# A change to a kernel

A Trainium2 kernel in Tile. Each change is traced through the code before it is run; then its result is given, and at the end why.

## The inputs

From the reference program:

~~~python
D_MODEL = 1024
BATCH = 1
SEQ = 1024
DEPTH = 2
GRID_W = 64
CTX_LEN = 256
HEAD_DIM = 64
ATTN_HEADS = 8
ATTN_KV_HEADS = 2
ATTN_GROUP = ATTN_HEADS // ATTN_KV_HEADS
ATTN_WIDTH = ATTN_HEADS * HEAD_DIM
KV_WIDTH = ATTN_KV_HEADS * HEAD_DIM
ATTN_SCALE = HEAD_DIM ** -0.5
Q_BLOCK = 128
ROPE_THETA = 10000.0
HYENA_WIDTH = 256
HYENA_ORDER = 2
SHORT_CONV = 3
FILTER_BANDS = 16
FILTER_EMB = 1 + 2 * FILTER_BANDS
FILTER_HIDDEN = 64
HYENA_TARGET = 1e-2
HYENA_FAST_DECAY_PCT = 0.3
HYENA_SLOW_DECAY_PCT = 1.5
HYENA_MIN_DECAY = math.log(HYENA_TARGET) / HYENA_SLOW_DECAY_PCT
HYENA_MAX_DECAY = math.log(HYENA_TARGET) / HYENA_FAST_DECAY_PCT
GLA_HEADS = 4
GLA_DK = 32
GLA_DV = 64
GLA_K_WIDTH = GLA_HEADS * GLA_DK
GLA_V_WIDTH = GLA_HEADS * GLA_DV
GLA_GATE_RANK = 16
GLA_GATE_TAU = 16.0
GLA_CHUNK = 64
MIX_WIDTH = ATTN_WIDTH + HYENA_WIDTH + GLA_V_WIDTH
FFN_HIDDEN = -(-8 * D_MODEL // (3 * 256)) * 256
N_MOD = 6
NORM_EPS = 1e-6
IN_WIDTH = sum(IN_SPLITS)
~~~

The reference program's inputs, by name, type and shape:

~~~text
x: float32 [1, 1024, 1024]
c: float32 [1, 1024]
ctx: float32 [1, 256, 1024]
c_ctx: float32 [1024]
ada_w: float32 [2, 1024, 6144]
ada_b: float32 [2, 6144]
norm1_g: float32 [2, 1024]
w_in: float32 [2, 1024, 2336]
q_norm_g: float32 [2, 64]
k_norm_g: float32 [2, 64]
hy_conv_w: float32 [2, 3, 768]
hy_conv_b: float32 [2, 768]
filt_w1: float32 [2, 33, 64]
filt_b1: float32 [2, 64]
filt_w2: float32 [2, 64, 64]
filt_b2: float32 [2, 64]
filt_w3: float32 [2, 64, 1024]
filt_freq: float32 [2, 64]
hy_bias: float32 [2, 2, 256]
gla_gate_w: float32 [2, 2, 16, 128]
gla_gate_b: float32 [2, 2, 128]
out_norm_g: float32 [2, 1024]
w_out: float32 [2, 1024, 1024]
norm2_g: float32 [2, 1024]
ffn_w1: float32 [2, 1024, 2816]
ffn_w3: float32 [2, 1024, 2816]
ffn_w2: float32 [2, 2816, 1024]
final_norm_g: float32 [1024]
~~~

## The kernel

This version passes the check below. Parts that the changes do not touch are left out, as marked.

~~~python
import math
from contextlib import ExitStack
import numpy as np
import concourse.bass as bass
import concourse.tile as tile
from concourse import mybir
F32 = mybir.dt.float32
F32R = mybir.dt.float32r
BF16 = mybir.dt.bfloat16
U32 = mybir.dt.uint32
AF = mybir.ActivationFunctionType
ALU = mybir.AluOpType
AX = mybir.AxisListType
P = 128
D = 1024
KC = D // P
NLAT, NCTX = 1024, 256
NTOK = NLAT + NCTX
BLK = [(0, 512), (512, 512), (1024, 256)]
DEPTH = 2
HID = 2816
NHC = HID // P
EPS = 1e-6
TWO_PI = 2.0 * math.pi
MAGIC = 1.5 * 2.0 ** 23
C_Q, C_K, C_V, C_HY, C_GQ, C_GK, C_GV, C_GR, C_GF = 0, 512, 640, 768, 1536, 1664, 1792, 2048, 2304
R_ADAB, R_N1, R_N2, R_CW, R_CB, R_HB, R_GB, R_ON, R_END = 0, 48, 56, 64, 82, 88, 92, 94, 102
def _round12(a):
    b = np.asarray(a, np.float32).view(np.uint32).astype(np.uint64)
    b = (b + 0x7FF + ((b >> 12) & 1)) & ~np.uint64(0xFFF)
    return b.astype(np.uint32).view(np.float32)
def _hilo(m):
    m = np.asarray(m, np.float64)
    hi = _round12(m.astype(np.float32))
    lo = _round12((m - hi).astype(np.float32))
    return hi, lo
def _pk(m):
    t, k = m.shape
    return np.stack([x.reshape(t // P, P, k).transpose(1, 0, 2).reshape(P, -1) for x in _hilo(m)])
def _consts():
# ... lines 41 to 58 left out
    c["c_hb"] = hb.reshape(P, 256)
    def half(L):
        k, s = np.arange(L // 2), np.arange(L // 2)
        return np.cos(np.pi * (2 * k[None] + 1) * (2 * s[:, None] + 1) / (2 * L))
# ... lines 63 to 92 left out
OFF = {}
# ... lines 94 to 97 left out
DFT_W = _o
class Builder:
    def __init__(self, tc, A, out, dbg=None):
        self.tc, self.nc, self.A, self.out = tc, tc.nc, A, out
        self.dbg = dbg or {}
        self.uid = 0
        self.epoch = None
    def nm(self, s):
        self.uid += 1
        return f"{s}_{self.uid}"
    def dump(self, name, ap):
        if name in self.dbg:
            self.nc.sync.dma_start(out=self.dbg[name], in_=ap)
    def pool(self, name, bufs=1, **kw):
        return self.tc.tile_pool(name=self.nm(name), bufs=bufs, **kw)
    def t(self, pool, shape, dt, tag, bufs=None):
        kw = {} if bufs is None else {"bufs": bufs}
        return pool.tile(shape, dt, name=self.nm(tag), tag=tag, **kw)
    def ps(self, role=None):
        role = self.role if role is None else role
        if role is None:
            role = self.cyc[self.nps % len(self.cyc)]
            self.nps += 1
        return self.psum.tile([P, 512], F32, name=self.nm("ps"), tag=f"ps{role}", bufs=2)
    def act_table(self, name):
        if self.epoch is not None:
            self.epoch.__exit__(None, None, None)
        ins = self.nc.scalar.preload_act_table_set(name)
        self.tc.keep_in_program_order(ins)
        self.epoch = self.tc.issue_after(getattr(ins, "ins", ins))
        self.epoch.__enter__()
    def mm(self, out, w, x, start, stop):
        self.nc.tensor.matmul(out, w, x, start=start, stop=stop)
    def mm3(self, out, w, x, start, stop):
        self.mm(out, w[0], x[0], start, False)
        self.mm(out, w[0], x[1], False, False)
        self.mm(out, w[1], x[0], False, stop)
    def tr(self, out, in_, n=P):
        self.nc.tensor.transpose(out, in_, self.ident[:n, :n])
    def lo(self, eng, out, x, hi):
        eng.tensor_tensor(out=out, in0=x, in1=hi.bitcast(F32), op=ALU.subtract)
    def rsqrt(self, pool, v, n, tag, eps=None):
# ... lines 140 to 151 left out
    def setup(self, es):
        nc, tc, A = self.nc, self.tc, self.A
        self.role, self.nps, self.cyc = None, 0, (0, 1, 2, 3)
        self.psum = es.enter_context(tc.tile_pool(name="psum", bufs=8, space=bass.MemoryType.PSUM))
        self.const = es.enter_context(tc.tile_pool(name="const", bufs=1, side="right"))
        self.dram = es.enter_context(tc.tile_pool(name="dram", bufs=1, space=bass.MemoryType.DRAM))
# ... lines 158 to 162 left out
        self.sel = self.t(cp, [P, 2, 2], F32, "sel")
# ... lines 164 to 192 left out
        self.sp_d = [self.t(d, [2, 2, P, 9, 256], F32, f"sp_d{l}") for l in range(DEPTH)]
        self.spc_d = self.t(d, [2, 2, P, 3, 256], F32, "spc_d")
        self.f2_d = self.t(d, [2, 64, NTOK], F32, "f2_d")
    def vectors(self, vp):
        nc, A = self.nc, self.A
        for srcs in ((("c", None, 8), ("c_ctx", None, 8), ("filt_b1", None, 1), ("filt_b2", None, 1), ("filt_freq", None, 1),
# ... lines 199 to 202 left out
            at, r = {}, 0
            for n, dst, cnt in srcs:
                cnt *= 1 if dst is None else DEPTH
                ds = " ".join("abc"[:len(A[n].shape)])
                flat = A[n].rearrange(f"{ds} -> ({ds})") if len(A[n].shape) > 1 else A[n]
                nc.sync.dma_start(out=raw[r:r + cnt], in_=flat.rearrange("(c p) -> c p", p=P))
                at[n] = r
# ... lines 210 to 212 left out
            if "c" in at:
                nc.scalar.activation(self.silc.rearrange("p k w -> p w k"), ps[:, 0:16].rearrange("p (w k) -> p w k", w=2), AF.Silu)
                nc.vector.tensor_copy(self.fvec, ps[:, 16:19])
                nc.vector.tensor_scalar_mul(self.fng, ps[:, at["final_norm_g"]:at["final_norm_g"] + 8], -0.5)
            for n, dst, cnt in srcs:
                if dst is not None:
                    o = ps[:, at[n]:at[n] + 2 * cnt].rearrange("p (l c) -> p l c", l=2)
                    nc.vector.tensor_scalar_mul(self.vecs[:, :, dst:dst + cnt], o, -0.5 if n == "out_norm_g" else 1.0)
    def ada_mod(self, l, part, c0, rows, ps):
        nc = self.nc
        m0, n = c0 // P, rows.shape[1] // P
        for m in range(n):
            self.tr(ps[:, 2 * m:2 * m + 2], rows[:, m * P:(m + 1) * P], 2)
        r = R_ADAB + part * 8 + m0
        b = self.vec[l][:, r:r + n].unsqueeze(2).to_broadcast([P, n, 2])
        nc.vector.tensor_tensor(out=self.mod[l][:, part * 8 + m0:part * 8 + m0 + n, :],
                                in0=ps[:, :2 * n].rearrange("p (a b) -> p a b", b=2), in1=b, op=ALU.add)
    def ada_pe(self, l, part, wp):
        nc = self.nc
        ps = [self.ps(), self.ps()]
        for k in range(KC):
            raw = self.t(wp, [P, D], F32, "ada", 3)
            nc.sync.dma_start(out=raw, in_=self.A["ada_w"][l, k * P:(k + 1) * P, part * D:(part + 1) * D])
            for i in range(2):
                self.mm(ps[i][:2], self.silc[:, k, :], raw[:, i * 512:(i + 1) * 512], k == 0, k == KC - 1)
        for i in range(2):
            rows = self.t(wp, [2, 512], F32, "adar", 1)
            nc.scalar.copy(rows, ps[i][:2])
            self.ada_mod(l, part, i * 512, rows, ps[i])
    def ada_dve(self, l, part, half, wp):
        nc = self.nc
        acc = self.t(wp, [P, 2, 512], F32, "adaacc", 1)
        c0 = half * 512
        for k in range(KC):
            raw = self.t(wp, [P, 512], F32, "adv", 2)
            nc.sync.dma_start(out=raw, in_=self.A["ada_w"][l, k * P:(k + 1) * P, part * D + c0:part * D + c0 + 512])
            for w in range(2):
                s = self.silc[:, k, w:w + 1]
                if k == 0:
                    nc.vector.tensor_scalar(out=acc[:, w], in0=raw, scalar1=s, scalar2=None, op0=ALU.mult)
                else:
                    nc.vector.scalar_tensor_tensor(out=acc[:, w], in0=raw, scalar=s, in1=acc[:, w], op0=ALU.mult, op1=ALU.add)
        ps = self.ps()
        for w in range(2):
            self.mm(ps[:2], self.sel[:, w], acc[:, w], w == 0, w == 1)
        rows = self.t(wp, [2, 512], F32, "adar", 1)
        nc.scalar.copy(rows, ps[:2])
        self.ada_mod(l, part, c0, rows, ps)
    def norm_scale(self, l, which):
        nc = self.nc
        sc = self.mod[l][:, (1 if which == 1 else 4) * 8:(1 if which == 1 else 4) * 8 + 8, :]
        g = self.vec[l][:, (R_N1 if which == 1 else R_N2):(R_N1 if which == 1 else R_N2) + 8]
        a = self.t(self.const, [P, 8, 2], F32, f"nsc{l}{which}")
        nc.vector.tensor_scalar(out=a, in0=sc, scalar1=-0.5, scalar2=-0.5, op0=ALU.mult, op1=ALU.add)
        nc.vector.tensor_tensor(out=a, in0=a, in1=g.unsqueeze(2).to_broadcast([P, 8, 2]), op=ALU.mult)
        return a
    def inv_rms(self, h, n, tp):
        nc = self.nc
        acc = self.t(tp, [P, 512], F32, "nacc", 1)[:, :n]
        for k in range(KC):
            if k == 0:
                nc.scalar.activation(acc, h[:, k, :], AF.Square)
            else:
                sq = self.t(tp, [P, 512], F32, "nsq", 2)[:, :n]
                nc.scalar.activation(sq, h[:, k, :], AF.Square)
                nc.vector.tensor_tensor(out=acc, in0=acc, in1=sq, op=ALU.add)
        ps = self.ps()[:, :n]
        self.mm(ps, self.onesd, acc, True, True)
        return self.rsqrt(tp, ps, n, "nr", EPS)
    def norm_u(self, h, u, n, scale, shift, tp):
        nc = self.nc
        r = self.inv_rms(h, n, tp)
        for k in range(KC):
            x = self.t(tp, [P, 512], F32, "nx", 2)[:, :n]
            nc.vector.scalar_tensor_tensor(out=x, in0=h[:, k, :], scalar=scale[:, k:k + 1], in1=r, op0=ALU.mult, op1=ALU.mult)
            nc.scalar.activation(u[:, 0, k, :], x, AF.Identity, bias=shift[:, k:k + 1])
            nc.vector.scalar_tensor_tensor(out=u[:, 1, k, :], in0=x, scalar=shift[:, k:k + 1], in1=u[:, 0, k, :].bitcast(F32),
                                           op0=ALU.add, op1=ALU.subtract)
    def load_w(self, wp, src, n, lo_eng=None, bufs=None):
        nc = self.nc
        raw = self.t(wp, [P, KC, P], F32, "raw")
        nc.sync.dma_start(out=raw[:, :, :n], in_=src.rearrange("(k p) c -> p k c", p=P))
        hl = self.t(wp, [P, 2, KC, P], F32R, "hl", bufs)
        self.split(raw[:, :, :n], hl[:, 0, :, :n], hl[:, 1, :, :n], lo_eng)
        return hl
    def split(self, raw, hi, lo, lo_eng=None):
        self.nc.scalar.copy(hi, raw)
        self.lo(lo_eng or self.nc.gpsimd, lo, raw, hi)
    def load_h(self, hp, xp):
        nc, A = self.nc, self.A
        self.h = [self.t(hp, [P, KC, n], F32, f"h{b}") for b, (o, n) in enumerate(BLK)]
        def load(tci):
            src = A["x"][0, tci * P:(tci + 1) * P] if tci < 8 else A["ctx"][0, (tci - 8) * P:(tci - 7) * P]
            x = self.t(xp, [P, D], F32, "x", 3)
            nc.sync.dma_start(out=x, in_=src)
            return x
        xs = [load(tci) for tci in range(3)]
        yield
        for tci in range(10):
            x = xs.pop(0) if xs else load(tci)
            b, o = min(tci // 4, 2), (tci % 4) * P
            for g in range(2):
                ps = self.ps()
                for k in range(4):
                    self.tr(ps[:, k * P:(k + 1) * P], x[:, (4 * g + k) * P:(4 * g + k + 1) * P])
                nc.scalar.copy(self.h[b][:, 4 * g:4 * g + 4, o:o + P], ps.rearrange("p (k t) -> p k t", t=P))
    def sin_arg(self, pool, ps, b, fr, n):
        nc = self.nc
# ... lines 321 to 328 left out
        for c in (c1, c2, c3):
            nc.vector.scalar_tensor_tensor(out=a, in0=k, scalar=-c, in1=a, op0=ALU.mult, op1=ALU.add)
        nc.vector.tensor_scalar(out=a, in0=a, scalar1=3.1415925, scalar2=-3.1415925, op0=ALU.min, op1=ALU.max)
        o = self.t(pool, [P, 512], F32, "nr", 2)[:, :n]
        nc.scalar.activation(o, a, AF.Sin)
        return o
    def filter_mlp(self, fp, tp):
        nc, A = self.nc, self.A
        w1 = self.t(fp, [33, P], F32, "fw1")
        w2 = self.t(fp, [P, P], F32, "fw2")
        zs = self.t(fp, [33, NTOK], F32, "fz")
        vb = self.fvec
        nc.gpsimd.memset(w2, 0.0)
# ... lines 342 to 347 left out
        for o, m in BLK:
            z = zs[:, o:o + m]
            ps = self.ps()[:, :m]
            self.mm(ps, w1, z, True, True)
            h1 = self.sin_arg(tp, ps, vb[:, 0:1], vb[:, 2:3], m)
            ps = self.ps()[:, :m]
            self.mm(ps, w2, h1, True, True)
            h2 = self.sin_arg(tp, ps, vb[:, 1:2], vb[:, 2:3], m)
            nc.sync.dma_start(out=self.f2_d.rearrange("l p t -> (l p) t")[:, o:o + m], in_=h2)
    def load_dft(self, hp):
        dft = self.t(hp, [P, 2, DFT_W], F32R, "dft", 1)
        for s in range(2):
            self.nc.gpsimd.dma_start(out=dft[:, s], in_=self.A["c_dft"][s])
        return dft
    def filter_body(self, l, kind, fp, dft):
        nc, A = self.nc, self.A
        lat = kind == "l"
        self.nsg = {512: 3, 256: 4, "my": 5}
        n, t0 = (NLAT, 0) if lat else (NCTX, NLAT)
        dst = self.sp_d[l] if lat else self.spc_d
        def pg():
            return self.t(fp, [P, 1024], F32, "pg", 5)
        X1 = self.t(fp, [P, NLAT], F32R, "X1", 1)
        X2 = self.t(fp, [64, NLAT], F32R, "X2", 1)
        raw = pg()
        for i in range(2):
            nc.sync.dma_start(out=raw[64 * i:64 * i + 64, :n], in_=self.f2_d[l][:, t0:t0 + n])
        nc.scalar.copy(X1[:, :n], raw[:, :n])
        self.lo(nc.vector, X2[:, :n], raw[0:64, :n], X1[0:64, :n])
        yield
        for order in range(2):
            W1 = self.t(fp, [P, 512], F32R, "W1", 1)
            wr = self.t(fp, [P, 512], F32, "sg512", self.nsg[512])
            for i in range(2):
                nc.sync.dma_start(out=wr[64 * i:64 * i + 64], in_=A["filt_w3"][l][:, order * 512:order * 512 + 512])
            nc.scalar.copy(W1, wr)
            self.lo(nc.vector, W1[64:P], wr[64:P], W1[64:P])
            for hf in range(2):
                win = pg()
                nc.sync.dma_start(out=win[:, :n], in_=A["c_w" + kind].rearrange("p (a t) -> p a t", a=2)[:, hf])
                hs = []
                for pn in range(2):
                    c0 = pn * 256 + hf * P
                    h = pg()
                    for o in range(0, n, 512):
                        m = min(512, n - o)
                        ps = self.ps()[:, :m]
                        self.mm(ps, W1[:, c0:c0 + P], X1[:, o:o + m], True, False)
                        self.mm(ps, W1[0:64, c0:c0 + P], X2[:, o:o + m], False, True)
                        nc.vector.tensor_tensor(out=h[:, o:o + m], in0=ps, in1=win[:, o:o + m], op=ALU.mult)
                    hs.append(h)
                hp, hn = hs
                hd, hc = pg()[:, :n], pg()[:, :n]
                rev = hn[:, :n][:, ::-1][:, 0:n - 1]
                nc.scalar.copy(hd[:, 0:1], hp[:, 0:1])
                nc.scalar.copy(hc[:, 0:1], hp[:, 0:1])
                nc.vector.tensor_tensor(out=hd[:, 1:n], in0=hp[:, 1:n], in1=rev, op=ALU.subtract)
                nc.gpsimd.tensor_tensor(out=hc[:, 1:n], in0=hp[:, 1:n], in1=rev, op=ALU.add)
                s, q = hc, 0
                for L, cyc in [(L, False) for L in (1024, 512, 256) if L <= n] + [(256, True)]:
                    if cyc:
                        d = s
                    elif L == n:
                        d = hd
                    else:
                        d, s = self.halves(s, L, fp)
                    nk = L // 256
                    sp = self.t(fp, [P, 4, 256], F32, "spo", 1)
                    r = self.rot[:, 14:19] if cyc else None
                    for k, ps in enumerate(self.forward(d, L, cyc, dft, fp)):
                        pv = ps.rearrange("p (a c) -> p a c", a=2)
                        t = self.t(fp, [P, 2, P], F32, "t1", 2)
                        if cyc:
                            cc, ss = r[:, 0:1], r[:, 1:2]
                            t4 = self.t(fp, [P, P], F32, "t4", 1)
                            nc.scalar.activation(t4, pv[:, 1], AF.Copy, scale=r[:, 4:5])
                            nc.vector.scalar_tensor_tensor(out=sp[:, 1, 0:P], in0=pv[:, 0], scalar=r[:, 3:4], in1=t4,
                                                           op0=ALU.mult, op1=ALU.add)
                            cs = r[:, 2:3]
# ... lines 427 to 430 left out
                        nc.scalar.activation(t, pv[:, ::-1], AF.Copy, scale=ss)
                        nc.vector.scalar_tensor_tensor(out=sp[:, k, 0:P], in0=pv[:, 0], scalar=cc, in1=t[:, 0],
                                                       op0=ALU.mult, op1=ALU.add)
                        nc.vector.scalar_tensor_tensor(out=sp[:, k, P:256], in0=pv[:, 1], scalar=cs, in1=t[:, 1],
                                                       op0=ALU.mult, op1=ALU.subtract)
                    out = dst[order, hf]
                    nc.sync.dma_start(out=out[:, q:q + nk], in_=sp[:, :nk])
                    if cyc:
                        nc.sync.dma_start(out=out[:, q + 1, 0:P], in_=sp[:, 1, 0:P])
                    q += nk
                yield
    def start(self, hp, sp, tp):
        x = self.load_h(hp, sp)
        next(x)
        mlp = self.filter_mlp(sp, tp)
        next(mlp)
        self.vectors(sp)
        for _ in mlp:
            pass
        self.act_table("natural_log_exp_and_others")
        for _ in x:
            pass
        self.ada_pe(0, 1, sp)
        for i in range(2):
            self.ada_dve(0, 0, i, sp)
    def phase1(self, l):
        nc, A = self.nc, self.A
        last = l == DEPTH - 1
        W = A["w_in"][l]
        with ExitStack() as es:
            u = []
            up = es.enter_context(self.pool("u", reuse_waits="tile"))
            wc = self.pool("w1a", 2, side="right" if l == 0 else "left", reuse_waits="tile")
            wp = wc.__enter__()
            if l == 0:
                hp = self.hpool.__enter__()
            with ExitStack() as st:
# ... lines 468 to 473 left out
                for b, (o, n) in enumerate(BLK):
                    w = 0 if b < 2 else 1
                    u.append(self.t(up, [P, 2, KC, n], F32R, f"u{b}"))
                    self.norm_u(self.h[b], u[b], n, a[:, :, w], self.mod[l][:, 0:8, w], tp)
                    if not (last and b == 2):
                        for k in range(KC):
                            nc.sync.dma_start(out=self.h_d[k][:, o:o + n], in_=self.h[b][:, k, :])
            self.hpool.__exit__(None, None, None)
            if l == 0:
                fc = self.pool("filt", reuse_waits="tile")
                fp = fc.__enter__()
                self.cyc = (0, 1)
                dft = self.load_dft(fp)
                for kind in "lc":
                    for _ in self.filter_body(0, kind, fp, dft):
                        pass
                self.cyc = (2, 3)
            tpc = self.pool("t1", 2, side="right" if l == 0 else "left", reuse_waits="tile")
            tp = tpc.__enter__()
            def fm(wp, c0, blocks, evict, n=P):
                hl = self.load_w(wp, W[:, c0:c0 + n], n)
                for b in blocks:
                    ps = self.ps()[:n, :BLK[b][1]]
                    for k in range(KC):
                        self.mm3(ps, (hl[:, 0, k, :n], hl[:, 1, k, :n]), (u[b][:, 0, k, :], u[b][:, 1, k, :]), k == 0, k == KC - 1)
                    evict(b, ps)
            allb = [0, 1, 2]
            latb = [0, 1] if last else allb
            v = self.vec[l]
            for m in range(6):
                x = self.t(tp, [P, NTOK + 4], F32, "cx")
                for c in (0, NLAT + 1, NLAT + 2, NTOK + 3):
                    nc.vector.memset(x[:, c:c + 1], 0.0)
                pos = [1, 513, NLAT + 3]
                def ev(b, ps, x=x):
                    nc.scalar.copy(x[:, pos[b]:pos[b] + BLK[b][1]], ps)
                fm(wp, C_HY + m * P, latb, ev)
                y = self.t(tp, [P, NTOK], F32, "cy", 1)
                for s0, d0, n in ((0, 0, NLAT), (NLAT + 2, NLAT, NCTX))[:1 if last else 2]:
                    yy = y[:, d0:d0 + n]
                    nc.vector.tensor_scalar(out=yy, in0=x[:, s0:s0 + n], scalar1=v[:, R_CW + m:R_CW + m + 1],
# ... lines 515 to 525 left out
            self.kvp = self.pool("kvp", 1, side="right", reuse_waits="tile")
            kvp = self.kvp.__enter__()
            self.kraw = self.t(kvp, [P, 10, P], F32, "kraw")
            self.vraw = self.t(kvp, [P, 10, P], F32, "vraw")
            self.gsc = self.t(kvp, [P, 2, 3, 10], F32, "gsc")
            wp = es.enter_context(self.pool("w1", 2, reuse_waits="tile"))
            with self.pool("t1g", 2, reuse_waits="tile") as tp:
                self.gla_prep(l, last, W, wp, tp, fm, u, allb, latb)
            with self.pool("t1q", 2, reuse_waits="tile") as tp, self.pool("adaw", 1, reuse_waits="tile") as awp:
                if l == 0:
                    for i in range(2):
                        self.ada_dve(0, 2, i, awp)
                self.qkv(l, last, W, wp, tp, u)
    def load_tm(self, wp, srcs):
        nc = self.nc
        hl = self.t(wp, [P, 2, KC, 288], F32R, "tm")
        o = 0
        for s in srcs:
            n = s.shape[1]
            for c in range(0, n, P):
                m = min(P, n - c)
                raw = self.t(wp, [P, KC, P], F32, "raw")
                nc.sync.dma_start(out=raw[:, :, :m], in_=s[:, c:c + m].rearrange("(k p) c -> p k c", p=P))
                self.split(raw[:, :, :m], hl[:, 0, :, o:o + m], hl[:, 1, :, o:o + m])
                o += m
        return hl, o
    def tm(self, u, hl, n, tci):
        b, o = min(tci // 4, 2), (tci % 4) * P
        ps = self.ps()[:, :n]
        for k in range(KC):
            x = (u[b][:, 0, k, o:o + P], u[b][:, 1, k, o:o + P])
            self.mm(ps, x[0], hl[:, 0, k, :n], k == 0, False)
            self.mm(ps, x[0], hl[:, 1, k, :n], False, False)
            self.mm(ps, x[1], hl[:, 0, k, :n], False, k == KC - 1)
        return ps
    def log_sigmoid(self, tp, out, ps, n, b=None):
        nc = self.nc
        e = self.t(tp, [P, 512], F32, "ge")[:, :n]
        nc.scalar.activation(e, ps, AF.Abs, bias=0.0 if b is None else b)
        nc.scalar.activation(e, e, AF.Exp, scale=-1.0)
        nc.scalar.activation(e, e, AF.Ln, bias=1.0)
        if b is None:
            nc.vector.scalar_tensor_tensor(out=out, in0=ps, scalar=0.0, in1=e, op0=ALU.min, op1=ALU.subtract)
        else:
            m = self.t(tp, [P, 512], F32, "gm")[:, :n]
            nc.vector.tensor_scalar(out=m, in0=ps, scalar1=b, scalar2=0.0, op0=ALU.add, op1=ALU.min)
            nc.vector.tensor_tensor(out=out, in0=m, in1=e, op=ALU.subtract)
    def gla_prep(self, l, last, W, wp, tp, fm, u, allb, latb):
# ... lines 574 to 577 left out
        for tci in range(10):
            ps = self.tm(u, hl, n, tci)
            g = self.t(tp, [P, 256], F32, "gv")
            nc.scalar.copy(g, ps[:, :256])
            nc.sync.dma_start(out=self.gv_d[:, tci], in_=g)
            nc.vector.tensor_copy(lrt[:, tci], ps[:, 256:288])
# ... lines 584 to 597 left out
        def evq(b, ps):
            nc.scalar.activation(q[:, BLK[b][0]:BLK[b][0] + BLK[b][1]], ps, AF.Copy, scale=32.0 ** -0.5)
        def evk(b, ps):
            nc.scalar.copy(k[:, BLK[b][0]:BLK[b][0] + BLK[b][1]], ps)
# ... lines 602 to 604 left out
            def evr(b, ps, m=m):
                o, n = BLK[b]
                g = self.t(tp, [P, 512], F32, "gr")[:, :n]
                self.log_sigmoid(tp, g, ps, n)
                nc.scalar.activation(g, g, AF.Exp)
                nc.vector.tensor_tensor(out=g, in0=ps, in1=g, op=ALU.mult)
                nc.sync.dma_start(out=self.gr_d[m][:, o:o + n], in_=g)
# ... lines 612 to 616 left out
        for d in range(2):
            la = self.t(tp, [P, NTOK], F32, "t5", 3)
            for o, n in BLK:
                ps = self.ps()[:, :n]
                self.mm(ps, gw[:, d], lr[:, o:o + n], True, True)
                self.log_sigmoid(tp, la[:, o:o + n], ps, n, v[:, R_GB + d:R_GB + d + 1])
            G = self.t(tp, [P, NTOK], F32, "t5", 3)
            if d == 0:
                nc.vector.tensor_tensor_scan(out=G, data0=rst[:, 0:NTOK], data1=la, initial=0.0, op0=ALU.mult, op1=ALU.add)
            else:
                nc.vector.tensor_tensor_scan(out=G[:, ::-1], data0=rst[:, 1:NTOK + 1][:, ::-1], data1=la[:, ::-1], initial=0.0,
                                             op0=ALU.mult, op1=ALU.add)
            G3 = G.rearrange("p (c t) -> p c t", t=P)
# ... lines 630 to 638 left out
            nc.vector.tensor_copy(cc, c[:, :, 0])
            nc.vector.tensor_tensor(out=G3, in0=G3, in1=cc.unsqueeze(2).to_broadcast([P, 10, P]), op=ALU.subtract)
            E = self.t(tp, [P, NTOK], F32, "t5", 3)
            nc.scalar.activation(E, G, AF.Exp, scale=1.0 / 16)
            nc.scalar.activation(G, G, AF.Exp, scale=-1.0 / 16)
            nc.gpsimd.tensor_tensor(out=E, in0=E, in1=q, op=ALU.mult)
            nc.gpsimd.tensor_tensor(out=G, in0=G, in1=k, op=ALU.mult)
            nc.sync.dma_start(out=self.gq_d[d], in_=E)
            nc.sync.dma_start(out=self.gk_d[d], in_=G)
    def qkv(self, l, last, W, wp, tp, u):
        nc, A = self.nc, self.A
        rope = self.t(tp, [P, 8, 2, 64], F32, "rope", 1)
        nc.sync.dma_start(out=rope, in_=A["c_rope"].rearrange("p (c s f) -> p c s f", c=8, s=2))
        tabs = []
        for nm in ("q_norm_g", "k_norm_g"):
            g = self.t(tp, [P, 64], F32, "g" + nm, 1)
            nc.sync.dma_start(out=g, in_=A[nm][l].unsqueeze(0).to_broadcast([P, 64]))
            tb = self.t(tp, [P, 2, 8, 64], F32, "tab" + nm, 1)
            nc.vector.tensor_tensor(out=tb[:, 0], in0=rope[:, :, 0], in1=g.unsqueeze(1).to_broadcast([P, 8, 64]), op=ALU.mult)
            gs = g.rearrange("p (h f) -> p h f", h=2)[:, ::-1, :].unsqueeze(1).to_broadcast([P, 8, 2, 32])
            nc.vector.tensor_tensor(out=tb[:, 1].rearrange("p c (h f) -> p c h f", h=2),
                                    in0=rope[:, :, 1].rearrange("p c (h f) -> p c h f", h=2), in1=gs, op=ALU.mult)
            tabs.append((g, tb))
        mh = self.t(tp, [P, 1], F32, "mh", 1)
        nc.vector.memset(mh, -0.5)
        def heads(ps, nh, which, tci, out, scale):
            g, tb = tabs[which]
            n = nh * 64
            p3 = ps.rearrange("p (h f) -> p h f", f=64)
            sq = self.t(tp, [P, 256], F32, "hsq")[:, :n]
            nc.scalar.activation(sq, ps, AF.Square)
            ss = self.t(tp, [P, 4], F32, "hss")[:, :nh]
            nc.vector.tensor_reduce(out=ss, in_=sq.rearrange("p (h f) -> p h f", f=64), op=ALU.add, axis=AX.X)
            k = 1.0 / scale ** 2
            nc.vector.tensor_scalar(out=ss, in0=ss, scalar1=k / 64, scalar2=EPS * k, op0=ALU.mult, op1=ALU.add)
            nc.gpsimd.tensor_tensor(out=ss, in0=ss, in1=mh.to_broadcast([P, nh]), op=ALU.pow)
            x = self.t(tp, [P, 256], F32, "hx")[:, :n].rearrange("p (h f) -> p h f", f=64)
            nc.vector.tensor_tensor(out=x, in0=p3, in1=ss.unsqueeze(2).to_broadcast([P, nh, 64]), op=ALU.mult)
            if tci >= 8:
                nc.vector.tensor_tensor(out=out, in0=x, in1=g.unsqueeze(1).to_broadcast([P, nh, 64]), op=ALU.mult)
                return
            y = self.t(tp, [P, 256], F32, "hy")[:, :n].rearrange("p (h f) -> p h f", f=64)
            sw = x.rearrange("p h (s f) -> p h s f", s=2)[:, :, ::-1, :]
            nc.gpsimd.tensor_tensor(out=y.rearrange("p h (s f) -> p h s f", s=2), in0=sw,
                                    in1=tb[:, 1, tci].rearrange("p (s f) -> p s f", s=2).unsqueeze(1).to_broadcast([P, nh, 2, 32]),
                                    op=ALU.mult)
            nc.vector.tensor_tensor(out=x, in0=x, in1=tb[:, 0, tci].unsqueeze(1).to_broadcast([P, nh, 64]), op=ALU.mult)
            nc.vector.tensor_tensor(out=out, in0=x, in1=y, op=ALU.add)
        hl, n = self.load_tm(wp, [W[:, C_K:C_K + 256]])
        for tci in range(10):
            ps = self.tm(u, hl, n, tci)
            nc.scalar.copy(self.vraw[:, tci], ps[:, P:2 * P])
            heads(ps[:, :P], 2, 1, tci, self.kraw[:, tci].rearrange("p (h f) -> p h f", f=64), 1.0)
        for half in range(2):
            hl, n = self.load_tm(wp, [W[:, C_Q + half * 256:C_Q + half * 256 + 256]])
            for tci in range(8 if last else 10):
                ps = self.tm(u, hl, n, tci)
                o = self.t(tp, [P, 4, 64], F32, "ho")
                heads(ps, 4, 0, tci, o, 0.125)
                for h in range(4):
                    nc.sync.dma_start(out=self.q_d[half * 4 + h][:, tci], in_=o[:, h])
    def headnorm(self, tp, o, chunk, b0, n, l, v=None, gate=None):
        nc = self.nc
        if v is None:
            sq = self.t(tp, [P, 512], F32, "hn")[:, :n]
            nc.scalar.activation(sq, o, AF.Square)
            v = self.ps()[:, :n]
            self.mm(v, self.blk, sq, True, True)
            r = self.rsqrt(tp, v, n, "hr", EPS)
        else:
# ... lines 709 to 714 left out
    def attn_kv(self, ap, kvh):
        nc = self.nc
        K1 = self.t(ap, [P, NTOK], F32R, "K1")
        K2 = self.t(ap, [65, NTOK], F32R, "K2")
        kd = self.t(ap, [P, 10, 2, 64], F32, "kd", 1)
        src = self.kraw[:, :, kvh * 64:kvh * 64 + 64]
# ... lines 721 to 723 left out
        for b, (o, n) in enumerate(BLK):
# ... lines 725 to 727 left out
            hi = self.t(ap, [P, 512], F32, "khi", 1)[:, :n]
            nc.scalar.copy(K1[:, o:o + n], ps)
            nc.scalar.copy(K2[0:64, o:o + n], ps[0:64])
            nc.vector.tensor_copy(hi[64:P], K1[64:P, o:o + n].bitcast(F32))
            nc.vector.tensor_tensor(out=K1[64:P, o:o + n], in0=ps[64:P], in1=hi[64:P], op=ALU.subtract)
        V = []
        for j in range(2):
            t = self.t(ap, [P, 10, P], F32, f"V{j}")
            nc.scalar.copy(t[:, :, 64 * j:64 * j + 64], self.vraw[:, :, kvh * 64:kvh * 64 + 64])
            nc.gpsimd.memset(t[:, :, 64 - 64 * j:P - 64 * j], 1.0)
            V.append(t)
        return K1, K2, V
    def attn_q(self, last, ap, h, ops, b):
# ... lines 741 to 743 left out
        nt, c0 = n // P, o // P
# ... lines 745 to 749 left out
        Z = self.zt[self.nz % 3]
        self.nz += 1
        mx = self.t(ap, [P, 4, 3], F32, "mx", 2)
        ps = self.ps(0)[:, :n]
# ... lines 754 to 764 left out
        ps = self.ps(0)[:, :n]
# ... lines 766 to 769 left out
    def attn_o(self, ap, h, ops, b, Q, ot, v):
# ... lines 771 to 775 left out
        X = self.ps(2)[:, :n]
# ... lines 777 to 788 left out
    def attention(self, l, last, ap, np_):
# ... lines 790 to 795 left out
        for kvh in range(2):
            ops = self.attn_kv(ap, kvh)
            yield
            for pr in range(2):
                for b in blks:
# ... lines 801 to 803 left out
                    Q = [self.attn_q(last, ap, h0 + j, ops, b) for j in range(2)]
# ... lines 805 to 808 left out
                    yield
    def hyena(self, l, last, hp, np_, dft):
        nc = self.nc
        self.nsg = {512: 5, 256: 6, "my": 8}
        jobs = [("l", NLAT, 0)] + ([] if last else [("c", NCTX, NLAT)])
        for kind, n, t0 in jobs:
# ... lines 815 to 823 left out
    def sig(self, hp, L):
        if L == 1024:
            return self.t(hp, [P, 1024], F32, "pg", 5)
        return self.t(hp, [P, L], F32, f"sg{L}", self.nsg[L])
    def halves(self, s, L, hp):
        nc = self.nc
        d, c = self.sig(hp, L), self.sig(hp, L)
        nc.vector.tensor_tensor(out=d, in0=s[:, 0:L], in1=s[:, L:2 * L], op=ALU.subtract)
        nc.gpsimd.tensor_tensor(out=c, in0=s[:, 0:L], in1=s[:, L:2 * L], op=ALU.add)
        return d, c
    def mat(self, dft, nm, i, c0, w, cols):
        o = OFF[nm] + i * w + c0
        return dft[:, 0, o:o + cols], dft[:, 1, o:o + cols]
    def forward(self, d, L, cyc, dft, hp):
        nc = self.nc
        h = L // 2
# ... lines 840 to 856 left out
        for k in range(nk):
# ... lines 858 to 865 left out
            yield ps
    def hyena_conv(self, l, kind, n, t0, order, hf, z, dft, hp):
        nc = self.nc
        spec = (self.sp_d[l] if kind == "l" else self.spc_d)[order, hf]
# ... lines 870 to 932 left out
    def gla(self, l, last, gp, np_):
# ... lines 934 to 947 left out
        for d in range(2):
            order = [8, 9] + list(range(8)) if d == 0 else [9, 8] + list(range(7, -1, -1))
            S = None
            for i, c in enumerate(order):
# ... lines 952 to 963 left out
                if S is None:
                    S = kv
                else:
# ... lines 967 to 969 left out
                    S = S2
# ... lines 971 to 1014 left out
    def phase2(self, l):
        last = l == DEPTH - 1
        with ExitStack() as es:
            ap = es.enter_context(self.pool("attn", reuse_waits="tile"))
            np_ = es.enter_context(self.pool("hn", 2, reuse_waits="tile"))
            dp = self.pool("dft", 1, reuse_waits="tile")
            dft = self.load_dft(dp.__enter__())
            at = self.attention(l, last, ap, np_)
            def step(g):
                self.role = 3
                r = next(g, "end")
                self.role = None
                return r
            step(at)
            with self.pool("hy", 1, reuse_waits="tile") as hp:
                hy = self.hyena(l, last, hp, np_, dft)
                done = False
                while not done:
                    step(at)
                    done = step(hy) == "end"
            if not last:
                with self.pool("filt", 1, reuse_waits="tile") as fp:
                    f = self.filter_body(l + 1, "l", fp, dft)
                    step(f)
                    done = False
                    while not done:
                        step(at)
                        done = step(f) == "end"
            dp.__exit__(None, None, None)
            with self.pool("gla", 1, reuse_waits="tile") as gp:
                gl = self.gla(l, last, gp, np_)
                while True:
                    a = step(at)
                    g = step(gl)
                    if a == "end" and g == "end":
                        break
        self.kvp.__exit__(None, None, None)
    def phase3(self, l):
        nc, A = self.nc, self.A
        last = l == DEPTH - 1
        blks = [0, 1] if last else [0, 1, 2]
        self.hpool = self.pool("h", 1, side="right")
        hp = self.hpool.__enter__()
# ... lines 1058 to 1062 left out
        with ExitStack() as es:
# ... lines 1064 to 1066 left out
            ws = []
            for m in range(8):
                raw = self.t(wp, [P, KC, P], F32, "raw")
                nc.sync.dma_start(out=raw, in_=A["w_out"][l][:, m * P:(m + 1) * P].rearrange("(k p) c -> p k c", p=P))
                hl = self.t(wo, [P, 2, KC, P], F32R, "wo")
                self.split(raw, hl[:, 0], hl[:, 1])
                ws.append(hl)
            if l == 0:
                awp = es.enter_context(self.pool("adaw", 1))
                for part in (3, 4, 5):
                    for i in range(2):
                        self.ada_dve(0, part, i, awp)
            for b in blks:
                o, n = BLK[b]
                w = 0 if b < 2 else 1
                ys = []
                for k in range(KC):
                    raw = self.t(yp, [P, 512], F32, "yr", 3)[:, :n]
                    nc.sync.dma_start(out=raw, in_=self.y_d[k][:, o:o + n])
                    y = self.t(yp, [P, 2, 512], F32R, "y", 10)
                    self.split(raw, y[:, 0, :n], y[:, 1, :n], nc.vector)
                    ys.append(y)
                for m in range(8):
                    ps = self.ps()[:, :n]
                    for k in range(KC):
                        self.mm3(ps, (ws[m][:, 0, k], ws[m][:, 1, k]), (ys[k][:, 0, :n], ys[k][:, 1, :n]), k == 0, k == KC - 1)
                    h = self.h[b][:, m, :]
                    nc.vector.scalar_tensor_tensor(out=h, in0=ps, scalar=self.mod[l][:, 16 + m, w:w + 1], in1=h,
                                                   op0=ALU.mult, op1=ALU.add)
    def phase4(self, l):
        nc, A = self.nc, self.A
        last = l == DEPTH - 1
        blks = [0, 1] if last else [0, 1, 2]
        with ExitStack() as es:
            up = es.enter_context(self.pool("u2"))
            u = {b: self.t(up, [P, 2, KC, BLK[b][1]], F32R, f"u{b}") for b in blks}
            a = self.norm_scale(l, 2)
            with self.pool("n2", 2) as tp:
                for b in blks:
                    w = 0 if b < 2 else 1
                    self.norm_u(self.h[b], u[b], BLK[b][1], a[:, :, w], self.mod[l][:, 24:32, w], tp)
            self.act_table("silu_and_others")
            wp = es.enter_context(self.pool("w4", 2, reuse_waits="tile"))
            gp = es.enter_context(self.pool("g", 2, reuse_waits="tile"))
            nt = NLAT if last else NTOK
            ada = [] if last else [(p, i) for p in range(6) for i in range(2)]
            awp = None if last else es.enter_context(self.pool("adaw", 1, reuse_waits="tile"))
            for m0 in range(0, NHC, 2):
                gs, w2s = [], []
                for m in range(m0, m0 + 2):
                    c = slice(m * P, (m + 1) * P)
                    g = self.t(gp, [P, 2, nt], F32R, "g")
                    w1 = self.load_w(wp, A["ffn_w1"][l][:, c], P, bufs=3)
                    w3 = self.load_w(wp, A["ffn_w3"][l][:, c], P, bufs=3)
                    raw = self.t(wp, [P, KC, P], F32, "raw")
                    nc.sync.dma_start(out=raw.rearrange("p a b -> p (a b)"), in_=A["ffn_w2"][l][c, :])
                    w2 = self.t(wp, [P, 2, KC, P], F32R, "w2")
                    self.split(raw, w2[:, 0], w2[:, 1])
                    for b in blks:
                        o, n = BLK[b]
                        p1, p3 = self.ps()[:, :n], self.ps()[:, :n]
                        for ps, wt in ((p1, w1), (p3, w3)):
                            for k in range(KC):
                                self.mm3(ps, (wt[:, 0, k], wt[:, 1, k]), (u[b][:, 0, k], u[b][:, 1, k]), k == 0, k == KC - 1)
                        s = self.t(gp, [P, 512], F32, "s", 2)[:, :n]
                        nc.scalar.activation(s, p1, AF.Silu)
                        nc.vector.tensor_tensor(out=s, in0=p3, in1=s, op=ALU.mult)
                        nc.scalar.copy(g[:, 0, o:o + n], s)
                        self.lo(nc.vector, g[:, 1, o:o + n], s, g[:, 0, o:o + n])
                    gs.append(g)
                    w2s.append(w2)
                for b in blks:
                    o, n = BLK[b]
                    w = 0 if b < 2 else 1
                    for k in range(KC):
                        ps = self.ps()[:, :n]
                        for i in range(2):
                            self.mm3(ps, (w2s[i][:, 0, k], w2s[i][:, 1, k]), (gs[i][:, 0, o:o + n], gs[i][:, 1, o:o + n]),
                                     i == 0, i == 1)
                        h = self.h[b][:, k, :]
                        nc.vector.scalar_tensor_tensor(out=h, in0=ps, scalar=self.mod[l][:, 40 + k, w:w + 1], in1=h,
                                                       op0=ALU.mult, op1=ALU.add)
                for _ in range(2 if m0 == 0 else 1):
                    if ada:
                        self.ada_dve(l + 1, *ada.pop(0), awp)
    def finish(self):
        nc = self.nc
        with self.pool("fin", 2) as tp:
            for b in range(2):
                o, n = BLK[b]
                r = self.inv_rms(self.h[b], n, tp)
                for k in range(KC):
                    h = self.h[b][:, k, :]
                    nc.vector.scalar_tensor_tensor(out=h, in0=h, scalar=self.fng[:, k:k + 1], in1=r, op0=ALU.mult, op1=ALU.mult)
                for j in range(n // P):
                    ot = self.t(tp, [P, D], F32, "ot")
                    for g in range(2):
                        ps = self.ps()
                        for k in range(4):
                            self.tr(ps[:, k * P:(k + 1) * P], self.h[b][:, 4 * g + k, j * P:(j + 1) * P])
                        nc.scalar.copy(ot[:, g * 512:(g + 1) * 512], ps)
                    nc.sync.dma_start(out=self.out[0, o + j * P:o + (j + 1) * P], in_=ot)
        self.hpool.__exit__(None, None, None)
    def build(self):
        with ExitStack() as es:
# ... lines 1172 to 1179 left out
            self.act_table("natural_log_exp_and_others")
            self.finish()
            self.epoch.__exit__(None, None, None)
_INS = ["x", "c", "ctx", "c_ctx", "ada_w", "ada_b", "norm1_g", "w_in", "q_norm_g", "k_norm_g", "hy_conv_w", "hy_conv_b",
        "filt_w1", "filt_b1", "filt_w2", "filt_b2", "filt_w3", "filt_freq", "hy_bias", "gla_gate_w", "gla_gate_b",
        "out_norm_g", "w_out", "norm2_g", "ffn_w1", "ffn_w3", "ffn_w2", "final_norm_g"]
def kernel(**inputs):
    import concourse.bacc as bacc
    from concourse.bass_utils import run_bass_kernel_spmd
    nc = bacc.Bacc("TRN2", target_bir_lowering=False, num_devices=1)
    arrays, A = {}, {}
    data = {n: np.ascontiguousarray(inputs[n]) for n in _INS}
    data.update({n: np.ascontiguousarray(a) for n, a in _consts().items()})
    for n, a in data.items():
        arrays[f"in_{n}"] = a
        A[n] = nc.dram_tensor(f"in_{n}", a.shape, mybir.dt.from_np(a.dtype), kind="ExternalInput").ap()
    out = nc.dram_tensor("out_0", (1, NLAT, D), F32, kind="ExternalOutput").ap()
# ... lines 1197 to 1201 left out
~~~

## The check

Each version is built for the chip and then run in the instruction-level simulator with its race detector on. The run must end, and the outputs must be finite and agree with the reference within bounds. A version can fail by a data race, a semaphore race, a deadlock, NaN or inf, wrong values, a read of memory that it has not written, or a refusal by the build. The simulator fills memory that was never written with NaN and refuses most reads of bytes that still belong to an earlier tile. Tile gives a tile its slot at its first write; tiles of one tag take their slots in the order in which the code first writes them, while other ready work may be reordered; a deadlock over slots is found when the kernel is built.

## Change 1, to the kernel above

~~~diff
--- before.py
+++ after.py
@@ -239,9 +239,9 @@
             rows = self.t(wp, [2, 512], F32, "adar", 1)
             nc.scalar.copy(rows, ps[i][:2])
             self.ada_mod(l, part, i * 512, rows, ps[i])
-    def ada_dve(self, l, part, half, wp):
-        nc = self.nc
-        acc = self.t(wp, [P, 2, 512], F32, "adaacc", 1)
+    def ada_dve(self, l, part, half, wp, accs=1):
+        nc = self.nc
+        acc = self.t(wp, [P, 2, 512], F32, "adaacc", accs)
         c0 = half * 512
         for k in range(KC):
             raw = self.t(wp, [P, 512], F32, "adv", 2)
@@ -252,12 +252,14 @@
                     nc.vector.tensor_scalar(out=acc[:, w], in0=raw, scalar1=s, scalar2=None, op0=ALU.mult)
                 else:
                     nc.vector.scalar_tensor_tensor(out=acc[:, w], in0=raw, scalar=s, in1=acc[:, w], op0=ALU.mult, op1=ALU.add)
-        ps = self.ps()
-        for w in range(2):
-            self.mm(ps[:2], self.sel[:, w], acc[:, w], w == 0, w == 1)
-        rows = self.t(wp, [2, 512], F32, "adar", 1)
-        nc.scalar.copy(rows, ps[:2])
-        self.ada_mod(l, part, c0, rows, ps)
+        def finish():
+            ps = self.ps()
+            for w in range(2):
+                self.mm(ps[:2], self.sel[:, w], acc[:, w], w == 0, w == 1)
+            rows = self.t(wp, [2, 512], F32, "adar", 1)
+            nc.scalar.copy(rows, ps[:2])
+            self.ada_mod(l, part, c0, rows, ps)
+        return finish
     def norm_scale(self, l, which):
         nc = self.nc
         sc = self.mod[l][:, (1 if which == 1 else 4) * 8:(1 if which == 1 else 4) * 8 + 8, :]
@@ -359,21 +361,20 @@
         for s in range(2):
             self.nc.gpsimd.dma_start(out=dft[:, s], in_=self.A["c_dft"][s])
         return dft
-    def filter_body(self, l, kind, fp, dft):
+    def filter_body(self, l, kinds, fp, dft):
         nc, A = self.nc, self.A
-        lat = kind == "l"
         self.nsg = {512: 3, 256: 4, "my": 5}
-        n, t0 = (NLAT, 0) if lat else (NCTX, NLAT)
-        dst = self.sp_d[l] if lat else self.spc_d
         def pg():
             return self.t(fp, [P, 1024], F32, "pg", 5)
-        X1 = self.t(fp, [P, NLAT], F32R, "X1", 1)
-        X2 = self.t(fp, [64, NLAT], F32R, "X2", 1)
-        raw = pg()
-        for i in range(2):
-            nc.sync.dma_start(out=raw[64 * i:64 * i + 64, :n], in_=self.f2_d[l][:, t0:t0 + n])
-        nc.scalar.copy(X1[:, :n], raw[:, :n])
-        self.lo(nc.vector, X2[:, :n], raw[0:64, :n], X1[0:64, :n])
+        X1 = self.t(fp, [P, NTOK], F32R, "X1", 1)
+        X2 = self.t(fp, [64, NTOK], F32R, "X2", 1)
+        for kind in kinds:
+            n, t0 = (NLAT, 0) if kind == "l" else (NCTX, NLAT)
+            raw = pg()
+            for i in range(2):
+                nc.sync.dma_start(out=raw[64 * i:64 * i + 64, :n], in_=self.f2_d[l][:, t0:t0 + n])
+            nc.scalar.copy(X1[:, t0:t0 + n], raw[:, :n])
+            self.lo(nc.vector, X2[:, t0:t0 + n], raw[0:64, :n], X1[0:64, t0:t0 + n])
         yield
         for order in range(2):
             W1 = self.t(fp, [P, 512], F32R, "W1", 1)
@@ -382,7 +383,10 @@
                 nc.sync.dma_start(out=wr[64 * i:64 * i + 64], in_=A["filt_w3"][l][:, order * 512:order * 512 + 512])
             nc.scalar.copy(W1, wr)
             self.lo(nc.vector, W1[64:P], wr[64:P], W1[64:P])
-            for hf in range(2):
+            for hf, kind in [(hf, kind) for hf in range(2) for kind in kinds]:
+                lat = kind == "l"
+                n, t0 = (NLAT, 0) if lat else (NCTX, NLAT)
+                dst = self.sp_d[l] if lat else self.spc_d
                 win = pg()
                 nc.sync.dma_start(out=win[:, :n], in_=A["c_w" + kind].rearrange("p (a t) -> p a t", a=2)[:, hf])
                 hs = []
@@ -392,8 +396,8 @@
                     for o in range(0, n, 512):
                         m = min(512, n - o)
                         ps = self.ps()[:, :m]
-                        self.mm(ps, W1[:, c0:c0 + P], X1[:, o:o + m], True, False)
-                        self.mm(ps, W1[0:64, c0:c0 + P], X2[:, o:o + m], False, True)
+                        self.mm(ps, W1[:, c0:c0 + P], X1[:, t0 + o:t0 + o + m], True, False)
+                        self.mm(ps, W1[0:64, c0:c0 + P], X2[:, t0 + o:t0 + o + m], False, True)
                         nc.vector.tensor_tensor(out=h[:, o:o + m], in0=ps, in1=win[:, o:o + m], op=ALU.mult)
                     hs.append(h)
                 hp, hn = hs
@@ -452,7 +456,7 @@
             pass
         self.ada_pe(0, 1, sp)
         for i in range(2):
-            self.ada_dve(0, 0, i, sp)
+            self.ada_dve(0, 0, i, sp)()
     def phase1(self, l):
         nc, A = self.nc, self.A
         last = l == DEPTH - 1
@@ -484,9 +488,8 @@
                 fp = fc.__enter__()
                 self.cyc = (0, 1)
                 dft = self.load_dft(fp)
-                for kind in "lc":
-                    for _ in self.filter_body(0, kind, fp, dft):
-                        pass
+                for _ in self.filter_body(0, "cl", fp, dft):
+                    pass
                 self.cyc = (2, 3)
             tpc = self.pool("t1", 2, side="right" if l == 0 else "left", reuse_waits="tile")
             tp = tpc.__enter__()
@@ -532,10 +535,8 @@
             with self.pool("t1g", 2, reuse_waits="tile") as tp:
                 self.gla_prep(l, last, W, wp, tp, fm, u, allb, latb)
             with self.pool("t1q", 2, reuse_waits="tile") as tp, self.pool("adaw", 1, reuse_waits="tile") as awp:
-                if l == 0:
-                    for i in range(2):
-                        self.ada_dve(0, 2, i, awp)
-                self.qkv(l, last, W, wp, tp, u)
+                ada = [] if last else [self.ada_dve(0, 2, i, awp, 2) for i in range(2)]
+                self.qkv(l, last, W, wp, tp, u, ada)
     def load_tm(self, wp, srcs):
         nc = self.nc
         hl = self.t(wp, [P, 2, KC, 288], F32R, "tm")
@@ -645,7 +646,7 @@
             nc.gpsimd.tensor_tensor(out=G, in0=G, in1=k, op=ALU.mult)
             nc.sync.dma_start(out=self.gq_d[d], in_=E)
             nc.sync.dma_start(out=self.gk_d[d], in_=G)
-    def qkv(self, l, last, W, wp, tp, u):
+    def qkv(self, l, last, W, wp, tp, u, ada):
         nc, A = self.nc, self.A
         rope = self.t(tp, [P, 8, 2, 64], F32, "rope", 1)
         nc.sync.dma_start(out=rope, in_=A["c_rope"].rearrange("p (c s f) -> p c s f", c=8, s=2))
@@ -691,6 +692,9 @@
             heads(ps[:, :P], 2, 1, tci, self.kraw[:, tci].rearrange("p (h f) -> p h f", f=64), 1.0)
         for half in range(2):
             hl, n = self.load_tm(wp, [W[:, C_Q + half * 256:C_Q + half * 256 + 256]])
+            if half == 1:
+                for f in ada:
+                    f()
             for tci in range(8 if last else 10):
                 ps = self.tm(u, hl, n, tci)
                 o = self.t(tp, [P, 4, 64], F32, "ho")
@@ -1073,9 +1077,8 @@
                 ws.append(hl)
             if l == 0:
                 awp = es.enter_context(self.pool("adaw", 1))
-                for part in (3, 4, 5):
-                    for i in range(2):
-                        self.ada_dve(0, part, i, awp)
+                ada = [(part, i) for part in (3, 4, 5) for i in range(2)]
+            fin = None
             for b in blks:
                 o, n = BLK[b]
                 w = 0 if b < 2 else 1
@@ -1093,6 +1096,10 @@
                     h = self.h[b][:, m, :]
                     nc.vector.scalar_tensor_tensor(out=h, in0=ps, scalar=self.mod[l][:, 16 + m, w:w + 1], in1=h,
                                                    op0=ALU.mult, op1=ALU.add)
+                    if l == 0 and m % 3 == 1:
+                        if fin:
+                            fin()
+                        fin = self.ada_dve(0, *ada.pop(0), awp, 2) if ada else None
     def phase4(self, l):
         nc, A = self.nc, self.A
         last = l == DEPTH - 1
@@ -1111,6 +1118,7 @@
             nt = NLAT if last else NTOK
             ada = [] if last else [(p, i) for p in range(6) for i in range(2)]
             awp = None if last else es.enter_context(self.pool("adaw", 1, reuse_waits="tile"))
+            fins = []
             for m0 in range(0, NHC, 2):
                 gs, w2s = [], []
                 for m in range(m0, m0 + 2):
@@ -1146,9 +1154,9 @@
                         h = self.h[b][:, k, :]
                         nc.vector.scalar_tensor_tensor(out=h, in0=ps, scalar=self.mod[l][:, 40 + k, w:w + 1], in1=h,
                                                        op0=ALU.mult, op1=ALU.add)
-                for _ in range(2 if m0 == 0 else 1):
-                    if ada:
-                        self.ada_dve(l + 1, *ada.pop(0), awp)
+                for f in fins:
+                    f()
+                fins = [self.ada_dve(l + 1, *ada.pop(0), awp) for _ in range(min(len(ada), 2 if m0 == 0 else 1))]
     def finish(self):
         nc = self.nc
         with self.pool("fin", 2) as tp:
~~~

### Trace

1. Hunks in order.
- `ada_dve`: new argument `accs=1` sets the slot count of tag "adaacc". The matmul, copy and `ada_mod` tail moves into a returned closure `finish`.
- `filter_body`: takes `kinds`. X1 and X2 widen to NTOK, W1 is shared, and the loop runs over (hf, kind).
- `start`: calls the closure at once.
- `phase1`: one `filter_body(0, "cl", …)`; two `ada_dve(0, 2, i, awp, 2)` whose closures go to `qkv`.
- `qkv`: runs the closures at `half == 1`.
- `phase3`: six `ada_dve` calls spread over m, finished one step late.
- `phase4`: `fins` is carried from one m0 trip to the next, with `accs` left at 1.

2. Closure scoping in `ada_dve`. `finish` uses `acc`, `c0`, `part`, `l`, `wp` and `nc`, all locals of that one call, so each closure keeps its own tile. `acc[:, w]` is fully written by the k = 0 multiply and the later adds before any matmul reads it. The matmul operands (SBUF `sel` and `acc`, PSUM output) are as before.

3. `filter_body` with "cl". For kind c, n = 256 and t0 = 1024: `X1[:, t0:t0 + n]` writes columns 1024 to 1279. For l, columns 0 to 1023. The matmul reads `X1[:, t0 + o:t0 + o + m]`: for c, o = 0 gives 1024 to 1279; for l, o = 0 and 512 give 0 to 511 and 512 to 1023. Every column is written before `yield`. In `phase2`, kinds is "l", so only columns 0 to 1023 are written and only those are read.
   Tag "pg" has 5 slots. Before the spectra, each trip needs `win`, two `h`, `hd` and `hc`, which makes five, and the start-up raws are dead after the copy and subtract. `lat`, `n`, `t0` and `dst` are set at the top of each trip, before the spectra. W1 is written once per order and read by both kinds. X1 and X2 each grow by 1024 bytes per partition; the pool total cannot be formed from the printed lines. The yield count per generator for "l" is unchanged: one, then four. Parts of the spectrum branch are left out.

4. `phase1` and `qkv`. Two accumulators with two slots can both be live. Closures run after the second query `load_tm`, while pool "adaw" is still open. Each closure's "adar" tile (1 slot) is released after its transposes. `ada_mod` then writes `mod[0]` columns 16 to 23, which `phase3` reads as `16 + m`. The old guard `l == 0` becomes `not last`, the same thing at DEPTH 2. Growth is one 4096-byte slot.

5. `phase3` trips, l = 0. `m % 3 == 1` holds at m = 1, 4 and 7, in three blocks: 9 hits. Hit 1 has `fin` None and starts (3,0). Hits 2 to 6 finish the previous one and start the next, so hit 6 starts (5,1). Hit 7 (b = 2, m = 1) finishes (5,1) and sets `fin` to None, since `ada` is empty. Hits 8 and 9 do nothing. All six finish before `phase4(0)`. For l = 1 the name `ada` is unset, but `l == 0 and …` stops first.

6. `phase4`, slots. At m0 = 0, `fins` gets two closures with one "adaacc" slot. Question: does this deadlock? The second accumulator's first write must wait for the release of the first, and that needs the first closure's matmuls, emitted only at the end of m0 = 2. Does that closure depend on the second accumulator? It reads only its own `acc`, takes a `ps` tile ahead of the second closure's, and uses "adar" first. The work of trip m0 = 2 in between reads neither accumulator. The second accumulation can therefore be held back while other ready work goes on, until the first closure frees the slot. The "adv" loads for the held accumulation fill two slots that nothing else needs before then. No cycle is visible; the cost is delay.

7. `phase4`, does every closure run? NHC = 22, so `range(0, NHC, 2)` gives m0 = 0, 2, …, 20: 11 trips. `ada` starts with 12 entries.
   - m0 = 0: `fins` empty; pops (0,0) and (0,1), 10 left.
   - m0 = 2: runs those two; pops (1,0), 9 left.
   - m0 = 10: runs (4,0), pops (4,1), 5 left… a recount is due here.

8. Correction to the middle trip: after m0 = 2 the pops are (1,1) at 4, (2,0) at 6, (2,1) at 8, (3,0) at 10, (3,1) at 12, (4,0) at 14, (4,1) at 16, (5,0) at 18 and (5,1) at 20. So m0 = 10 runs (2,1) and pops (3,0), leaving 5. At m0 = 20 the trip runs (5,0), then `min(len(ada), 1)` is 1 and (5,1) is popped. Its accumulation is emitted and its closure is put in `fins`.

9. Who runs that last closure? After the `fins = […]` line the loop ends, and the next printed line is `def finish(self)`, a different method. `fins` is a local and is dropped. The old loop ran the tail inside `ada_dve`, so all twelve completed. Now `ada_mod(1, 5, 512, …)` is never emitted. With m0 = 512 // 128 = 4 and n = 4, the missing write is `mod[1][:, 44:48, :]`.

10. Who reads those bytes? `phase4(1)` uses `scalar=self.mod[l][:, 40 + k, w:w + 1]`. For k = 4 to 7 and w = 0 this is columns 44 to 47. No printed line other than `ada_mod` writes `mod`; its allocation is in left-out `setup` lines. Nothing printed gives these columns a value, so the simulator holds NaN there. The scalar multiplies `ps` and adds into `h[:, 4..7, :]`, which `inv_rms` then sums over all chunks, so the entire output would be spoilt.

11. Weighing. The missing last closure is certain on every schedule: a read of four never-written modulation chunks in the layer-1 FFN residual, with NaN following directly. The one-slot accumulator at m0 = 0 is the only earlier candidate, at build time, and it shows no cycle. The forecast is a failure by reading memory that was never written, with NaN as its visible form.

Verdict before the run: it reads memory that it has not written, or goes out of bounds (chance of passing: 3 in 100).

### Result

The version read memory that it had not written, or went out of bounds.

~~~text
RuntimeError: Attempt to read data for sbuf tensor mod1_13_87 (id: 18) accessed memory that's uninitialized
~~~

## Trying a fix

Step 9 found it: `mod1_13_87` is `mod[1]`, whose columns 44 to 47 lack the closure of part 5, half 1, popped at m0 = 20. The repair must run the leftover `fins` after the loop, while `awp` is open. `qkv` and `phase3` already drain theirs.

~~~diff
--- before.py
+++ after.py
@@ -1158,4 +1158,6 @@
                     f()
                 fins = [self.ada_dve(l + 1, *ada.pop(0), awp) for _ in range(min(len(ada), 2 if m0 == 0 else 1))]
+            for f in fins:
+                f()
     def finish(self):
         nc = self.nc
~~~

The final closure now writes `mod[1][:, 44:48, :]` before `phase4(1)` reads it, so all twelve halves complete. At layer 1 `fins` is empty and nothing is added. No tile grows, and the closure takes its "adar" slot after (5,0) has released it. The failing version reached the simulator, so its one-slot accumulator did build. The remaining risk is a later fault or wrong values that the stopped run hid. Chance of passing: 95 in 100.

The patched version passed the check.

The run confirms that the twelfth closure was the missing writer and that the one-slot accumulator builds and runs; the patched version was not run on a chip. The patch cures the fault and takes back nothing of the change, since the last tail had no later trip to be deferred to. Popping two halves at m0 = 2 as well would also finish all twelve inside the loop (not run). That `mod1_13_87` is `mod[1]` rests on its name, since the allocation is left out.

## Why change 1 failed

The deciding rule comes from the code: every closure that `ada_dve` returns must be called, because `ada_mod` is the only printed code that writes `mod`. Before the change each call of `ada_dve` ran its own tail, so no half could stay pending when the loop ended. A chip would use whatever those bytes held as the residual gate, so it would be harmed too (not run).

The trace in hindsight. The forecast was right, by the right cause. Steps 8 to 10 decided it. Step 7 is false in "m0 = 10: runs (4,0), pops (4,1)": that trip runs (2,1) and pops (3,0); step 8 corrected it. Step 11 is false in "with NaN as its visible form": the simulator refused the read itself. The doubt in step 6, two accumulators on one slot, is settled by the patched version, which keeps that arrangement in `phase4` and passed. Steps 3 and 10 rest partly on left-out lines: the spectrum branch and the allocation of `mod`.

To carry over. When work is split into a start and a deferred closure that the next loop trip calls, count starts and calls to the last trip, and check that something after the loop calls what is still pending.
